# One transformer block: attention branches, gated merge, convolutional feed-forward, final gate

A Trainium2 kernel in Tile, and a series of changes to it. Each change is traced through the code, then its result is given.

The host packs every 128×128 weight block in the order `_plan` lists it, eight blocks to an item, and the kernel walks these items through `stream`. Most items are loaded into a `raw` tile (five slots) and split by the Scalar and Vector engines into a high and a low part in `hi` and `lo` (seven slots each), and TensorE forms three products per operand pair. Some groups use a seven-product scheme: two packed items become four stream items, the middle two hold sums of weights, and `mixed` (`comb` in the gate groups) holds the matching sums of activations. Evacuations and other side work are queued with `defer`; each `tick` takes one new entry from `waiting` and runs the next stage of every running job. The order is written by hand under `manual_schedule`, while Tile supplies the semaphores and the waits for slots.

## The inputs

The reference program's inputs, by name, type and shape:

~~~text
x: float32 [1, 256, 2048]
p: float32 [1, 1, 256, 256]
g_mix_pre: float32 [1, 2048]
w_in: float32 [1, 2048, 10240]
w_branch_a: float32 [1, 512, 2048]
w_branch_b: float32 [1, 512, 2048]
w_out: float32 [1, 2048, 2048]
g_mix_post: float32 [1, 2048]
g_ffn_pre: float32 [1, 2048]
w_up: float32 [1, 2048, 11264]
conv_w: float32 [1, 3, 11264]
conv_b: float32 [1, 11264]
w_down: float32 [1, 5632, 2048]
g_ffn_post: float32 [1, 2048]
w_ple_in: float32 [1, 256, 2048]
w_ple_gate: float32 [1, 2048, 2048]
~~~

## The kernel

This version passes the check below. Parts that the changes do not touch are left out, as marked.

~~~python
import math
from contextlib import ExitStack
import concourse.bass as bass
import concourse.tile as tile
from concourse import mybir
from concourse._compat import with_exitstack
F32 = mybir.dt.float32
F32R = mybir.dt.float32r
AF = mybir.ActivationFunctionType
OP = mybir.AluOpType
PSUM = bass.MemoryType.PSUM
T = 256
D = 2048
KT = D // 128
DH = 128
NS = 4
NFF = 44
NQ = 4
QT = NFF // NQ
WA, WB = 12, 4
EPS = 1e-6
LNEXP = "natural_log_exp_and_others"
NEG = -1.0e30
NRAW = 5
NSPL = 7
FIRST = 4
HEAD = 7
EARLY = 8
WARM = 8
LATE = 2
PAIRS = 4
DROWS = 8
DSUM = (0, 3)
SETTLE = dict(even=8, turned=9)
TURNED = {("qk", s, 1): 3 for s in (2, 3)}
TURNED |= {("qk", 1, c): n for c, n in ((0, 1), (1, 2), (2, 2), (3, 2), (4, 3))}
STEPS = [(11, 15)] + [(1, 3, 3, 11, 11, 15)] * 3
PACE = {1: (1, 1, 2, 2), 2: (2,), 3: (2,)}
def _plan():
    plan = []
    def add(key, cols, nk, runs=None):
        plan.append((key, cols, runs or [list(range(nk))]))
    def paired(pairs):
        return [(4 * half + c, k) for a, b in pairs for half, k in ((0, a), (1, b), (0, b), (1, a)) for c in range(4)]
    def whole(ks):
        return [(c, k) for k in ks for c in range(8)]
    single = [[k] for k in range(KT)]
    q0 = {"q": (0, 3 * WA), "k": (WA, 3 * WA + WB), "v": (2 * WA, 3 * WA + 2 * WB)}
    def head(kind, s, c):
        return ("w_in", q0[kind][0] + c * NS + s if c < 3 else q0[kind][1] + s)
    for s in range(NS):
        qk = [head(kind, s, c) for kind in "qk" for c in range(4)]
        if s == 0:
            add("first", qk[:HEAD], KT, single)
        for c in range(HEAD if s == 0 else 0, 8):
            add(("qk", s, c), [qk[c]], KT)
        add(("v", s), [head("v", s, c) for c in range(4)], KT, single)
    o = 3 * (WA + WB)
    for j in range(0, KT, 4):
        gates = [[("w_in", o + kind * KT + n) for n in range(j, j + 4)] for kind in range(2)]
        if j == 0:
            add(("ga", j), gates[0], KT, single)
            add(("gb", j), gates[1], KT, single)
        else:
            order = paired([(p, p + 8) for p in range(PAIRS)]) + whole(_plain())
            plan.append((("gates", j), gates[0] + gates[1], order))
        add(("ba", j), [("w_branch_a", n) for n in range(j, j + 4)], NS, single[:NS])
        add(("bb", j), [("w_branch_b", n) for n in range(j, j + 4)], NS, single[:NS])
    add("out", [("w_out", j) for j in range(3)], KT, [list(range(KT - 4))] + single[KT - 4:])
    for j in range(3, KT):
        add(("out", j), [("w_out", j)], KT)
    e = [[("w_ple_in", j) for j in range(c, c + 4)] for c in range(0, KT, 4)]
    for c in range(2):
        add(("e", c), e[c], 2, single[:2])
    up = [("w_up", half * NFF + n) for n in range(NFF) for half in range(2)]
    add("up", up[:FIRST], KT, single)
    for q in range(NQ):
        for n in range(max(FIRST, q * 2 * QT), (q + 1) * 2 * QT):
            add(("up", n), [up[n]], KT)
        rows = list(range(q * QT, (q + 1) * QT))
        down = [("w_down", j) for j in range(KT)]
        add(("down", q, 8), down[8:12], 0, [[r] for r in rows])
        add("pad", down[:4], 0, [rows[:1]])
        plan.append((("pairs", "down", q), down[:8],
                     paired([(rows[r], rows[r + 1]) for r in range(0, DROWS, 2)]) + whole(rows[DROWS:])))
        add(("down", q, 12), down[12:], 0, [[r] for r in rows])
        add("pad", down[:4], 0, [rows[:1]])
    for c in range(2, 4):
        add(("e", c), e[c], 2, single[:2])
    pg = [("w_ple_gate", j) for j in range(KT)]
    add(("pg", 0), pg[:4], KT, single)
    plan.append((("pairs", "pg"), pg[4:12],
                 whole(range(8, 14)) + paired([(2 * p, 2 * p + 1) for p in range(PAIRS)]) + whole(range(14, KT))))
    add(("pg", 12), pg[12:], KT, single)
    return plan
def _pairs(group):
    key = group[0]
    if key[0] == "gates" or key[:2] == ("pairs", "pg"):
        return PAIRS
    return DROWS // 2 if key[0] == "pairs" else 0
def _plain():
    return [k for k in range(KT) if k % 8 >= PAIRS]
def _order(group):
    _, cols, runs = group
    if isinstance(runs[0], tuple):
        return runs
    return [(c, k) for run in runs for c in range(len(cols)) for k in run]
@with_exitstack
def hybrid_block_kernel(ctx: ExitStack, tc: tile.TileContext, head, gx, pT, convp, bias, masks, gains, w, out):
    nc = tc.nc
    PE, DVE, ACT = nc.tensor, nc.vector, nc.scalar
    keep = ctx.enter_context(tc.tile_pool(name="keep", bufs=1))
    wraw = ctx.enter_context(tc.tile_pool(name="wraw", bufs=NRAW))
    wsp = ctx.enter_context(tc.tile_pool(name="wsp", bufs=NSPL))
    tmp = ctx.enter_context(tc.tile_pool(name="tmp", bufs=1))
    ctx.enter_context(tc.manual_schedule())
    def f(ap):
        return ap.bitcast(F32)
    def scope(name, **kw):
        st = ExitStack()
        return st, st.enter_context(tc.tile_pool(name=name, bufs=1, reuse_waits="tile", **kw))
    NE = EARLY * HEAD // 8
    stream, used, sums_of, early_sums, short = [], 0, {}, [], []
    for g in _plan():
        if g[0] == "pad":
            short.append(used // 8)
        if _pairs(g):
            assert used % 8 == 0
            before = 6 if g[0][:2] == ("pairs", "pg") else 0
            while len(stream) < used // 8 + before + 2 * len(sums_of):
                stream.append(len(stream) - 2 * len(sums_of))
            for p in range(_pairs(g)):
                i, r = len(stream), len(stream) - 2 * len(sums_of)
                stream += [r, None, None, r + 1]
                sums_of[i] = i + 3
                if g[0][0] == "pairs" and p in DSUM:
                    early_sums.append(i)
        used += len(_order(g))
    while len(stream) < used // 8 + 2 * len(sums_of):
        stream.append(len(stream) - 2 * len(sums_of))
    NI = len(stream)
    sums = {i + 1 + n: (i, n) for i in sums_of for n in range(2)}
    part = {b for b in sums_of.values()}
    gate_sums = sorted(sums_of)[:3 * PAIRS]
    by_dma = {*gate_sums, *early_sums}
    place = {r: i for i, r in enumerate(stream) if r is not None}
    short = {place[r] for r in short}
    half_raw = {sums_of[i] for i in by_dma} | short
    part |= short
    gone = [0]
    for i, r in enumerate(stream):
        if i in sums:
            r = stream[sums[i][0]] if sums[i][1] else None
        gone.append(gone[-1] if r is None or i in sums_of else r + 1)
    assert place[NE] == NE
    raw, hi, lo = {}, {}, {}
    at = {"load": 0, "high": 0, "low": 0, "block": 0, "look": 0, "grow": 0, "hold": False}
    def load(i, a=0, b=1024):
        if i in half_raw:
            b = 512
        if i not in raw:
            raw[i] = wraw.tile([128, 1024], F32, name="raw")
        nc.sync.dma_start(raw[i][:, a:b], w[stream[i] - NE][:, a:b])
    first_block, lent = 0, []
    for g in _plan():
        if g[0][0] == "e":
            assert first_block % 8 == 0
            lent.append(place[first_block // 8])
        first_block += len(_order(g))
    def lend(half, acts):
        for n, i in enumerate(lent[2 * half:2 * half + 2]):
            k = KT // 2 + 4 * n
            hi[i], lo[i] = (acts[:, k + j:k + j + 2].rearrange("p a b -> p (a b)") for j in (0, 2))
    def reach(i):
        room = int(at["look"]) + 1
        while i < NI and (room > 0 or i in lent):
            room -= i not in lent
            i += 1
        return i - 1
    def high(i, a=0, b=1024, src=None):
        if i not in hi:
            hi[i] = wsp.tile([128, 1024], F32R, name="hi")
            lo[i] = wsp.tile([128, 1024], F32R, name="lo")
        if i in sums:
            for n, x in enumerate(weight_sums(i)):
                ACT.activation(hi[i][:, n * 512:(n + 1) * 512], x, AF.Copy)
            return
        if i in part:
            b = 512
        ACT.activation(hi[i][:, a:b], raw[i][:, a:b] if src is None else src, AF.Copy)
    def weight_sums(i):
        a, n = sums[i]
        w0, w1 = raw[a], raw[sums_of[a]]
        if i not in raw:
            if n == 0 or a in by_dma:
                x = mps["mp"].tile([128, 2, 512], F32, name="wsum", tag="wsum")
# ... lines 197 to 208 left out
    def add_ahead(*ms):
        for m in ms:
            if m < len(gate_sums):
                k = (4, 12, 0, 8)[m % PAIRS]
                sum_to(gate_sums[m], gh[:, G + k * T:G + (k + 4) * T])
    def sum_to(i, to):
        nc.sync.dma_start(to, w[stream[i] - NE])
        for c in (0, 512):
            nc.gpsimd.dma_start(to[:, c:c + 512], w[stream[i] + 1 - NE][:, 512:], accum_op=OP.add)
        raw[i + 1] = [to[:, :512], to[:, 512:]]
    def sum_early(start=False):
        if early_sums and (start or len(early_sums) != len(DSUM)):
            sum_to(early_sums.pop(0), mps["mp"].tile([128, 1024], F32, name="tsum", tag="tsum"))
    def low(i, a=0, b=1024, src=None):
        if i in sums:
# ... lines 224 to 226 left out
            if sums[i][1] and sums[i][0] in gate_sums:
                add_ahead(gate_sums.index(sums[i][0]) + PAIRS)
            elif sums[i][1] and sums[i][0] in by_dma:
                sum_early()
# ... lines 231 to 234 left out
    waiting, jobs, mps = [], [], {}
    def defer(*stages):
        waiting.append(list(stages))
    def due():
        if waiting:
            jobs.append(waiting.pop(0))
        now = [j.pop(0) for j in jobs]
        jobs[:] = [j for j in jobs if j]
        return now
# ... lines 244 to 250 left out
    def tick(i):
        now = due()
        for act, _ in now:
            act and act()
        before = at["high"]
        upto = -1 if at["hold"] else reach(i)
        at["look"] = min(at["look"] + at["grow"], NSPL - 1)
# ... lines 258 to 263 left out
        if not at["hold"]:
            lows(max(before, min(i + 2, at["high"])))
        for _, dve in now:
            late or dve and dve()
# ... lines 268 to 281 left out
    def item():
        h, l = block(8)
        return [(h[:, n:n + 512], l[:, n:n + 512]) for n in (0, 512)]
    plan = iter(_plan())
    def group(key):
        g = next(plan)
        assert g[0] == key, (g[0], key)
        k0, k1 = g[2][0][0], g[2][-1][-1]
        return [(c, k - k0, k == k0, k == k1) for c, k in _order(g)]
# ... lines 291 to 306 left out
    def mul1(ps, rhs, first, last):
        wh, wl = block()
        PE.matmul(ps, wh, rhs[:, :T], start=first, stop=False, skip_group_check=True)
        PE.matmul(ps, wh, rhs[:, T:], start=False, stop=False, skip_group_check=True)
        PE.matmul(ps, wl, rhs[:, :T], start=False, stop=last, skip_group_check=True)
    def mul3(ps, rhs, first=False):
        wh, wl = block()
        for n, (out, w, x) in enumerate(((ps[:, :T], wh, rhs[:, :T]), (ps[:, :T], wl, rhs[:, :T]),
                                         (ps[:, T:], wh, rhs[:, T:]))):
            PE.matmul(out, w, x, start=first and n == 0, stop=False, skip_group_check=True)
    banks = {"of": [], "n": 0}
    def bank():
        pool, bufs = banks["of"][banks["n"] % len(banks["of"])]
        banks["n"] += 1
        return pool.tile([128, 2 * T], F32, name="mm", bufs=bufs)
# ... lines 322 to 331 left out
    def both(ps, then):
        t1 = []
        def act():
            t1.append(tmp.tile([128, T], F32, name="t1", bufs=2))
            ACT.activation(t1[0], ps[:, T:], AF.Copy)
        def sum_to(out):
            DVE.tensor_tensor(out, ps[:, :T], t1[0], OP.add)
            return out
        return act, lambda: then(sum_to)
    def temp(name="s", bufs=4):
        return tmp.tile([128, T], F32, name=name, bufs=bufs)
    eps32 = keep.tile([128, 32], F32, name="epsb")
    epsb = eps32[:, :1]
    gh = keep.tile([128, 4 * KT + KT * T], F32, name="gh", tag="gh")
    g, h = gh[:, :4 * KT], gh[:, 4 * KT:].rearrange("p (k t) -> p k t", k=KT)
    u = keep.tile([128, KT, 2 * T], F32R, name="u", tag="u")
    yT = keep.tile([128, 2 * NS, 2 * T], F32R, name="yT", tag="acc")
    sq = keep.tile([128, 2, T], F32, name="sq")
    pTs = keep.tile([128, 2, 2 * T], F32R, name="pTs")
    ones = keep.tile([128, 128], F32R, name="ones")
    R = keep.tile([128, T], F32, name="R")
    cw = keep.tile([128, 2 * NFF, 4], F32, name="cw")
    Rc = keep.tile([128, 16], F32, name="Rc")
    def stats(t):
        return keep.tile([128, 8], F32, name=f"st{t}")
    for t in range(2):
        stats(t)
    def gain(n, k):
        return g[:, n * KT + k:n * KT + k + 1]
    def usplit(dst, k, src, gn=None, low=True):
        ACT.activation(dst[:, k, :T], src, AF.Copy, scale=1.0 if gn is None else gn)
        if low:
            ulow(dst, k, src, gn)
    def ulow(dst, k, src, gn=None):
        if gn is None:
            DVE.tensor_tensor(dst[:, k, T:], src, f(dst[:, k, :T]), OP.subtract)
        else:
            DVE.scalar_tensor_tensor(dst[:, k, T:], src, gn, f(dst[:, k, :T]), op0=OP.mult, op1=OP.subtract)
    def square(src):
        s2 = temp("t", 3)
        ACT.activation(s2, src, AF.Square)
        return s2
    def squares(src, k):
        if k < 2:
            return lambda: ACT.activation(sq[:, k], src[:, k], AF.Square), None
        s2 = []
        return (lambda: s2.append(square(src[:, k])),
                lambda: DVE.tensor_tensor(sq[:, k % 2], sq[:, k % 2], s2[0], OP.add))
    def squares2(src, ks):
        s2 = []
        def act():
            for k in ks:
                s2.append(sq if k == 0 else tmp.tile([128, 2, T], F32, name="s2", bufs=2))
                ACT.activation(s2[-1], src[:, k:k + 2], AF.Square)
        def dve():
            for k, t in zip(ks, s2):
                if k:
                    DVE.tensor_tensor(sq, sq, t, OP.add)
        return act, dve
    def rstd(ps):
        ln = tmp.tile([128, T], F32, name="ln")
        ACT.activation(ln, ps[:, :T], AF.Ln, scale=1.0 / D, bias=epsb)
        ms = tmp.tile([128, T], F32, name="ms")
        DVE.tensor_scalar(ms, ps[:, :T], 1.0 / D, EPS, op0=OP.mult, op1=OP.add)
        y = tmp.tile([128, T], F32, name="y")
# ... lines 397 to 400 left out
    def halves():
        sp = tmp.tile([128, 2 * T], F32R, name="sp", tag="s2", bufs=2)
# ... lines 403 to 406 left out
    def total(ps, sp):
        for n in range(2):
            PE.matmul(ps[:, :T], ones, sp[:, n * T:(n + 1) * T], start=n == 0, stop=n == 1)
        rstd(ps)
    Rq = tmp.tile([128, T], F32, name="Rq", tag="ms")
    H = T // 2
    Q, K, V, biases = {}, {}, {}, {}
    ACT.preload_act_table_set(LNEXP)
    NB = HEAD * 128
    G = 4 * KT
    hd_sc, hd = scope("hd")
    hd = hd.tile([128, G + EARLY * (T + NB)], F32, name="hd")
    first_in = hd[:, G:].rearrange("p (k c) -> p k c", k=EARLY)
    def pieces(k):
        cuts = {k * NB, (k + 1) * NB, *(c for c in range(0, EARLY * NB, 1024) if k * NB < c < (k + 1) * NB)}
        cuts = sorted(cuts | ({k * NB + 384} if k < 2 else set()))
        return [(a // 1024, a % 1024, (b - 1) % 1024 + 1, first_in[:, k, T + a - k * NB:T + b - k * NB])
                for a, b in zip(cuts, cuts[1:])]
    DVE.memset(f(ones), 1.0)
    DVE.memset(eps32, EPS)
    def early(k):
        o = G + k * (T + NB)
        cuts = [o if k else 0, o + T + 384, o + T + NB] if k < 2 else [o, o + T + NB]
        for c, d in zip(cuts, cuts[1:]):
            nc.sync.dma_start(hd[:, c:d], head[:, c:d])
    def inputs(a, b):
        nc.sync.dma_start(gh[:, G + a * T:G + b * T], gx[:, G + a * T:G + b * T])
# ... lines 434 to 443 left out
    pm1 = ctx.enter_context(tc.tile_pool(name="pm1", bufs=1, space=PSUM))
# ... lines 445 to 447 left out
    wide = pat.tile([128, 1024], F32, name="S")
    pss += [wide[:, :512], wide[:, 512:], pat.tile([128, 512], F32, name="po")]
    warm = pat.tile([128, 512], F32, name="z")
    def filler(n):
        for _ in range(n):
            PE.matmul(warm[:, :128], f(ones), f(ones), start=True, stop=True)
# ... lines 454 to 480 left out
    for c, k, first, last in todo:
        if c == 0:
            if k == EARLY:
                at["grow"] = 0.5
                defer(*[squares2(h, (j, j + 2)) for j in range(EARLY, KT, 4)])
            if EARLY - 2 <= k < KT - 2:
                usplit(u, k + 2, h[:, k + 2], hd[:, k + 2:k + 3])
# ... lines 488 to 490 left out
        if (c, k) == (3, KT - 2):
            total(pat.tile([128, 2 * T], F32, name="z"), sp)
# ... lines 493 to 507 left out
    mk = ab.tile([128, 4, 128], F32, name="mk")
    ident, keep01, neg = (mk[:, n] for n in range(3))
    tri = ab.tile([128, 128], F32R, name="tri")
    nc.sync.dma_start(mk, masks)
    nc.sync.dma_start(cw, convp)
    def qk_evac(s, c, ps):
        def then(sum_to):
            st, r = (Q, Rq) if c < 4 else (K, R)
            n = "q" if c < 4 else "k"
            if c % 4 == 0:
                st[s] = (ab.tile([128, 4, T], F32, name=n), ab.tile([128, 2, 640 if c < 4 else 896], F32R, name=n + "s"))
            DVE.tensor_tensor(st[s][0][:, c % 4], sum_to(temp()), r, OP.mult)
        def split(lo):
# ... lines 521 to 525 left out
            else:
                ACT.activation(to[0], x, AF.Copy)
        defer(both(ps, then), (lambda: split(False), lambda: split(True)))
    def split_at(x, gi):
        if x == "q":
            return (H, T, gi * H) if gi < 3 else (0, T, 3 * H)
        return (0, T, gi * T) if gi < 3 else (0, H, 3 * T)
# ... lines 533 to 536 left out
    qk_evac(0, HEAD, mm(("qk", 0, HEAD), u, ps=pat.tile([128, 512], F32, name="z")))
    defer((lambda: ACT.activation(tri, mk[:, 3], AF.Copy), None))
    pr = bank()
    for t in range(2):
# ... lines 541 to 544 left out
    def v_units(s):
        biases[s] = ab.tile([128, 1152], F32, name="bi")
# ... lines 547 to 559 left out
        V[s] = ab.tile([128, 2, 512], F32R, name="vs"), ab.tile([128, 512], F32, name="v")
# ... lines 561 to 563 left out
    def three(ps, w, x, first, last):
        for n, (i, j) in enumerate(((0, 0), (0, 1), (1, 0))):
            PE.matmul(ps, w[i], x[j], start=first and n == 0, stop=last and n == 2, skip_group_check=True)
    def attention(s):
        (q, qs), (k, ks) = Q[s], K[s]
        def part(x, gi, a, b):
            p, _, o = split_at(x, gi)
            return [(qs if x == "q" else ks)[:, i, o + a - p:o + b - p] for i in range(2)]
        bi = biases[s]
        P = []
        for t in range(2):
            n = 128 * (t + 1)
            ps = pat.tile([128, 1024], F32, name="S")
# ... lines 577 to 582 left out
            e = ab.tile([128, 3 * n], F32, name=f"e{t}")
# ... lines 584 to 591 left out
        ps = pat.tile([128, 512], F32, name="z")
        three(ps[:, :256], part("k", 3, 0, H), part("q", 3, 0, T), True, True)
        PE.matmul(ps[:, 256:384], k[:, 3, 128:], q[:, 3, 128:], start=False, stop=True, skip_group_check=True)
        z = ab.tile([128, 384], F32, name="z")
        l1 = ab.tile([128, 384], F32, name="l1")
# ... lines 597 to 603 left out
        l2 = ab.tile([128, 2, 384], F32R, name="l2", tag="l2")
# ... lines 605 to 608 left out
        def sums():
            ps = pat.tile([128, 512], F32, name="z")
# ... lines 611 to 618 left out
            z2.append(ab.tile([128, 2, T], F32R, name="z2", tag="l2"))
# ... lines 620 to 622 left out
        pt = [ab.tile([128, 2, 768], F32R, name="pt0"), ab.tile([128, 384], F32, name="pt1")]
        def turned(*kbs):
            for kb in kbs:
                ps = pat.tile([128, 1024], F32, name="S")
# ... lines 627 to 639 left out
        for b in range(2):
            ps = pat.tile([128, 512], F32, name="z" if b else "po")
# ... lines 642 to 674 left out
    for k in range(2):
        nc.sync.dma_start(pt[k], pT[:, k])
        defer((None, None), (None, None), (lambda k=k: usplit(pTs, k, pt[k], low=False), lambda k=k: ulow(pTs, k, pt[k])))
    def by_token(key, ps, src, at=()):
        assert next(plan)[0] == key
# ... lines 680 to 689 left out
    def gate(kind, ps):
        o = mp.tile([128, 2, 4 * 128], F32, name=kind, bufs=1 + (kind == "gb"))
        defer((lambda: [ACT.activation(o[:, t], ps[t], AF.Sigmoid, scale=Rc[:, t:t + 1]) for t in range(2)], None))
        return o
    def times(o, ps, then=None):
        def dve():
            for t in range(2):
                DVE.tensor_tensor(o[:, t], o[:, t], ps[t], OP.mult)
                then and DVE.tensor_tensor(o[:, t], o[:, t], then[:, t], OP.add)
        defer((None, dve))
    def turn_merged(j, o):
        ps = [bank() for _ in range(2)]
# ... lines 702 to 705 left out
        def part(low):
            for n in range(2):
# ... lines 708 to 710 left out
                else:
                    ACT.activation(to[:, :, :T], x, AF.Copy)
        defer((lambda: part(False), lambda: part(True)))
    idt = tmp.tile([128, 128], F32, name="idt", tag="ga", bufs=3)
    ACT.activation(idt, ident, AF.Copy)
# ... lines 716 to 721 left out
    def combine(p):
        ks, y = (p, p + 8), []
        def act():
            y.append(mp.tile([128, 6, 128], F32, name="comb"))
            for n, k in enumerate(ks):
                ACT.activation(y[0][:, 5 - n], h[:, k, :H], AF.Copy, scale=gain(0, k))
        def dve():
# ... lines 729 to 734 left out
            DVE.tensor_tensor(x[:, S4], x[:, S2], x[:, S4], OP.add)
            p == PAIRS - 1 and add_ahead(*range(2, PAIRS))
        def split(low):
            for n in range(5):
                if not low:
                    if not halves_of:
                        tag, bufs = spare.pop(0)
                        x = tmp.tile([128, 2, 1 + (tag == "s2"), 128], F32R, name="sp", tag=tag, bufs=bufs)
# ... lines 743 to 747 left out
        comb.append([])
        defer((act, dve), (lambda: split(False), lambda: split(True)))
    def three_wide(ps, x, w, first=False, last=False):
        for n, (i, j) in enumerate(((0, 0), (0, 1), (1, 0))):
            PE.matmul(ps, x[i], w[j], start=first and n == 0, stop=last and n == 2, skip_group_check=True)
    def gate_groups(j, merged):
# ... lines 754 to 756 left out
        def tokens(k, t):
            return [u[:, k, i * T + t * H:i * T + (t + 1) * H] for i in range(2)]
        for p in range(PAIRS):
            c = [[x[:, 0], x[:, 1]] for x in comb[p]]
            first, last = p == 0, p == PAIRS - 1
            w11, w22 = item()
            three_wide(P1, tokens(p, 0), w11, first, last)
            if last:
                ga = mp.tile([128, 2, 512], F32, name="ga")
# ... lines 766 to 775 left out
        gb = mp.tile([128, 2, 512], F32, name="gb", bufs=2)
        r = [Rc[:, t:t + 1] for t in range(2)]
        def add_to(to, ps, t, x, op=OP.add):
            DVE.scalar_tensor_tensor(to, ps, r[t], x, op0=OP.mult, op1=op)
        def sums_dve():
            add_to(gb[:, 0], P6, 0, ga[:, 0])
            add_to(gb[:, 1], P7, 0, gb[:, 0])
            add_to(ga[:, 1], P4, 0, gb[:, 1])
            for n in range(2):
                add_to(gb[:, n], P5, 0, gb[:, n], OP.subtract)
        defer((None, sums_dve))
        c = {(0, 0): P2, (0, 1): P3, (1, 0): bank(), (1, 1): bank()}
        ks = _plain()
# ... lines 789 to 795 left out
        def ends():
            for n, o in enumerate((ga, gb)):
                for t in range(2):
                    add_to(o[:, t], c[t, n], t, o[:, t])
        defer((None, ends), (lambda: [ACT.activation(o, o, AF.Sigmoid) for o in (ga, gb)], None))
        return ga, gb
    merged = None
    for j in range(0, KT, 4):
        if j:
            ga, gb = gate_groups(j, merged)
        else:
            for kind in ("ga", "gb"):
# ... lines 808 to 810 left out
                if kind == "ga":
# ... lines 812 to 820 left out
                    mg = mp.tile([128, KT, 2 * T], F32R, name="mg")
                    ga = gate("ga", ps)
                    rho = tmp.tile([128, H], F32, name="rho", tag="y")
                    DVE.reciprocal(rho, R[:, :H])
                    DVE.tensor_tensor(rho, rho, R[:, H:], OP.mult)
                    for p in range(PAIRS):
                        combine(p)
                    add_ahead(0, 1)
# ... lines 829 to 839 left out
    u2 = keep.tile([128, KT, 2 * T], F32R, name="u2", tag="u")
    lend(0, u2)
    ACT.preload_act_table_set(LNEXP)
    mix = keep.tile([128, KT, T], F32, name="mix", tag="acc")
# ... lines 844 to 853 left out
    def out_evac(j, ps):
        defer(both(ps, lambda sum_to: sum_to(mix[:, j])), squares(mix, j), scaled(mix, j, 1))
    def scaled(src, j, gi):
        return lambda: ACT.activation(src[:, j], src[:, j], AF.Copy, scale=gain(gi, j)), None
    def square_sum(last):
        DVE.tensor_tensor(sq[:, 0], sq[:, 0], sq[:, 1], OP.add)
        s2 = square(last)
        DVE.tensor_tensor(sq[:, 0], sq[:, 0], s2, OP.add)
# ... lines 862 to 886 left out
    def cut(src, k, t):
        return [src[:, k, i * T + t * H:i * T + (t + 1) * H] for i in range(2)]
    def turn(edst, src, dst):
# ... lines 890 to 896 left out
        def scale(n, a=0, b=2):
            if a == 0:
                ts[n] = tmp.tile([128, 2, T], F32, name="ts", tag="s2", bufs=2)
# ... lines 900 to 903 left out
        def add(n, a=0, b=2):
            k = 2 * n
            if b - a == 1:
                DVE.tensor_tensor(h[:, k + a], h[:, k + a], ts[n][:, a], OP.add)
            else:
                DVE.tensor_tensor(h[:, k:k + 2], h[:, k:k + 2], ts[n], OP.add)
            for k in range(k + a, k + b):
                usplit(dst, k, h[:, k], gn[k], low=False)
        def rest(k):
            ulow(dst, k, h[:, k], gn[k])
        def keep_e(n):
            c, t = divmod(n, 2)
            ACT.activation(edst[:, t, c * 512:(c + 1) * 512], pse[n], AF.Copy)
        def ahead():
            lows(at["high"])
            high(at["high"])
            at["high"] += 1
        keep_e(0)
        ahead()
        SINGLE = 4
# ... lines 924 to 950 left out
    hx = fp.tile([128, 2, D], F32, name="hx")
    idf = fp.tile([128, 128], F32, name="idf")
# ... lines 953 to 955 left out
    dram = ctx.enter_context(tc.tile_pool(name="dram", bufs=1, space=bass.MemoryType.DRAM))
    e0 = dram.tile([128, 2, D // 2], F32, name="e0")
    nc.sync.dma_start(e0, hx[:, :, :D // 2])
    sum_early()
    ff = keep.tile([128, 2, D], F32, name="ff", tag="acc")
    ft = fp.tile([128, QT, 2 * T], F32R, name="ft", tag="ft")
    cpad = fp.tile([128, 4, T + 2], F32, name="cpad", tag="cpad")
    DVE.memset(cpad[:, :, 0:2], 0.0)
    conv = {}
    def parts(n, k1, k2):
        y = []
        def sums():
            y.append(tmp.tile([128, 4, H], F32, name="y4", tag="s2", bufs=2))
# ... lines 969 to 972 left out
        def high():
            ACT.activation(mixed[:, n, 0], y[0], AF.Copy)
        def low():
            DVE.tensor_tensor(mixed[:, n, 1], y[0], f(mixed[:, n, 0]), OP.subtract)
        return sums, high, low
    def up_evac(n, ps):
        c = cpad[:, n % 4]
        y = conv[n] = tmp.tile([128, T], F32, name=f"cv{n % 2}", tag=("ga", "gb")[n % 2], bufs=LATE + 1)
# ... lines 981 to 983 left out
        def act2():
            if n % 2:
                ACT.activation(a, a, AF.Gelu_apprx_tanh)
            ACT.activation(y, c[:, 2:], AF.Identity, scale=cw[:, n, 2:3], bias=cw[:, n, 3:4])
        def dve2():
            DVE.scalar_tensor_tensor(y, c[:, 1:T + 1], cw[:, n, 1:2], y, op0=OP.mult, op1=OP.add)
            DVE.scalar_tensor_tensor(y, c[:, 0:T], cw[:, n, 0:1], y, op0=OP.mult, op1=OP.add)
            if n % 2:
                DVE.tensor_tensor(a, a, y, OP.mult)
        st = [(act_sum, dve_sum), (act2, dve2)]
        if n % 2:
            paired = t % 2 and t < DROWS
            sums, high, low = parts(t // 2, conv[n - 3], a) if paired else (None, None, None)
            def lower():
                ulow(ft, t, a)
                paired and sums()
            st.append((lambda: usplit(ft, t, a, low=False), lower))
            if paired:
                st.append((high, low))
        defer(*st)
    def home(c0):
        def go():
            pt = [bank() for _ in range(2)]
            for t in range(2):
                for k in range(4):
                    PE.transpose(pt[t][:, k * 128:(k + 1) * 128], h[:, c0 + k, t * H:(t + 1) * H], idf)
            defer((lambda: [ACT.activation(hx[:, t, c0 * 128:c0 * 128 + 512], pt[t], AF.Copy) for t in range(2)], None))
        return go
    def strassen(key, src, pairs, before, after, p1_to):
        assert next(plan)[0] == key
        bk = {}
        def add(name, x, w, last=False):
            first = name not in bk
            if first:
                bk[name] = bank()
            three_wide(bk[name], x, w, first, last)
        def plains(ks):
            for k in ks:
                w2 = item()
                for t in range(2):
                    for n in range(2):
                        add((t, n), cut(src, k, t), w2[n], k == after[-1])
        plains(before)
        for p, (k1, k2) in enumerate(pairs):
            last = p == len(pairs) - 1
            s = [[mixed[:, p, i, n] for i in range(2)] for n in range(4)]
            w11, w22 = item()
            add(1, cut(src, k1, 0), w11, last)
            if last:
                ACT.activation(p1_to, bk[1], AF.Copy)
            add((0, 1), s[3], w22)
            q, t3 = item()
            add(5, s[0], q, last)
            add(7, s[2], t3, last)
            t2, t4 = item()
            add((1, 0), cut(src, k2, 1), t4)
            add(6, s[1], t2, last)
            w21, _ = item()
            add((0, 0), cut(src, k2, 0), w21)
        yield bk
        plains(after)
        yield bk
    def quarter(c0):
        return {(t, n): ff[:, t, c0 + n * 512:c0 + (n + 1) * 512] for t in range(2) for n in range(2)}
    def join(o, bk):
        tt = DVE.tensor_tensor
        tt(o[0, 1], bk[6], o[0, 0], OP.add)
        tt(o[1, 0], bk[7], o[0, 1], OP.add)
        tt(o[1, 1], bk[5], o[1, 0], OP.subtract)
        tt(o[0, 1], bk[5], o[0, 1], OP.subtract)
    def join_to(o, bk, x):
        tt = DVE.tensor_tensor
        x2 = tmp.tile([128, 512], F32, name="x2", tag="s2", bufs=2)
# ... lines 1057 to 1064 left out
    def ends(o, bk):
        for at in ((0, 0), (0, 1), (1, 0), (1, 1)):
            DVE.tensor_tensor(o[at], o[at], bk[at], OP.add)
    def pad():
        assert next(plan)[0] == "pad"
        at["block"] += 4
# ... lines 1071 to 1085 left out
    def mid():
        total(bank(), sp)
        ACT.preload_act_table(AF.Gelu_apprx_tanh)
        for n, ps in enumerate(pss):
            up_evac(n, ps)
    at["grow"] = 1
    defer(*[squares2(h, (k, k + 2)) for k in range(0, KT, 4)])
    for n in range(FIRST, FIRST + 2):
        pss.append(mm(keys[n], u2, mid={3: home(8 * (n - FIRST)), 11: home(8 * (n - FIRST) + 4)}))
    flush()
    sp = halves()
    mixed = keep.tile([128, PAIRS, 2, 4, H], F32R, name="mixed", tag="gh")
    sm = tmp.tile([128, 2, 16], F32, name="sm", tag="ln")
    ss, base, ln, ms, y1, rs = sm[:, :, :4], sm[:, :, 4:5], sm[:, :, 5:6], sm[:, :, 6:7], sm[:, :, 7:8], sm[:, :, 8:9]
    def square_to(t, n):
        junk = tmp.tile([128, 512], F32, name="junk", tag="s2", bufs=2)
        ACT.activation(junk, ff[:, t, n * 512:(n + 1) * 512], AF.Square, accum_out=ss[:, t, n:n + 1])
    def weigh(t, n):
        o = ff[:, t, n * 512:(n + 1) * 512]
        DVE.tensor_tensor(o, o, g3[n // 2][:, n % 2 * 512:n % 2 * 512 + 512], OP.mult)
    def squared(ns):
        defer((lambda: [square_to(t, n) for n in ns for t in range(2)], lambda: [weigh(t, n) for n in ns for t in range(2)]))
    for q in range(NQ):
        for n in range(max(len(pss), q * 2 * QT), (q + 1) * 2 * QT):
# ... lines 1110 to 1113 left out
        if end:
            u3 = keep.tile([128, KT, 2 * T], F32R, name="u3", tag="u")
            lend(1, u3)
        def plain(c):
            ps = [bank() for _ in range(2)]
            def hold():
                lows(at["high"])
                at["hold"] = True
# ... lines 1122 to 1126 left out
            def evac(low, ps=ps, q=q, c=c):
                for t in range(2):
                    to = ff[:, t, c * 512:(c + 1) * 512]
                    if low == (q > 0):
                        if q == 0:
                            ACT.activation(to, ps[t], AF.Copy)
                        else:
                            DVE.tensor_tensor(to, to, ps[t], OP.add)
            defer((lambda: evac(False), lambda: evac(True)))
        plain(2)
        o = quarter(0)
        x = o[0, 0] if q == 0 else tmp.tile([128, 512], F32, name="x1", tag="s2", bufs=2)
        s = strassen(("pairs", "down", q), ft, [(r, r + 1) for r in range(0, DROWS, 2)], [], range(DROWS, QT), x)
        bk = next(s)
        defer((None, (lambda bk=bk, o=o: join(o, bk)) if q == 0 else lambda bk=bk, o=o, x=x: join_to(o, bk, x)))
        if end:
            g3 = []
            for n, name in enumerate(("wsum", "tsum")):
                g3.append(fp.tile([128, 1024], F32, name="g3", tag=name))
# ... lines 1146 to 1148 left out
        next(s)
        defer((None, lambda bk=bk, o=o: ends(o, bk)))
        if end:
            squared(range(2))
        ps = plain(3)
    flush()
    def small(t):
        DVE.scalar_tensor_tensor(ms[:, t], ss[:, t, 3:4], 1.0 / D, base[:, t], op0=OP.mult, op1=OP.add)
        DVE.scalar_tensor_tensor(ln[:, t], y1[:, t], -0.5, y1[:, t], op0=OP.mult, op1=OP.mult)
        DVE.tensor_tensor(ms[:, t], ms[:, t], ln[:, t], OP.mult)
        DVE.scalar_tensor_tensor(rs[:, t], ms[:, t], 1.5, y1[:, t], op0=OP.add, op1=OP.mult)
    def apply(a, b, ts=range(2)):
        for t in ts:
            DVE.scalar_tensor_tensor(hx[:, t, a:b], ff[:, t, a:b], rs[:, t], hx[:, t, a:b], op0=OP.mult, op1=OP.add)
# ... lines 1163 to 1173 left out
    ee = fp.tile([128, 2 * D + 3 * 512], F32, name="ee", tag="ft")
    xs = [ee[:, 2 * D + n * 512:2 * D + (n + 1) * 512] for n in range(3)]
    xs.append(fp.tile([128, 512], F32, name="xs", tag="cpad"))
    ee = ee[:, :2 * D].rearrange("p (t c) -> p t c", t=2)
    nc.sync.dma_start(ee[:, :, :D // 2], e0)
    turned = {}
    def turn_back(n):
        turned[n] = bank()
        for k in range(2):
            for t in range(2):
                a = (2 * n + k) * 128
                PE.transpose(turned[n][:, k * T + t * H:k * T + (t + 1) * H], hx[:, t, a:a + 128], idf)
    def high3(n):
        x, to = turned[n].rearrange("p (a b) -> p a b", a=2), u3[:, 2 * n:2 * n + 2]
        ACT.activation(to[:, :, :T], x, AF.Copy)
        if n < PAIRS:
            ACT.activation(xs[n], turned[n], AF.Copy)
    def low3(n):
        x, to = turned[n].rearrange("p (a b) -> p a b", a=2), u3[:, 2 * n:2 * n + 2]
        DVE.tensor_tensor(to[:, :, T:], x, f(to[:, :, :T]), OP.subtract)
    def mixture(n):
        x = xs[n]
        sums, high, low = parts(n, x[:, :T], x[:, T:])
        defer((None, sums), (high, low))
    def ahead():
        lows(at["high"])
        high(at["high"])
        at["high"] += 1
    pse = e_cols(1, lambda n: n == 6 and turn_back(0))
    apply(256, 512)
    turn_back(1)
    def keep_e(n):
        c, t = divmod(n, 2)
        ACT.activation(ee[:, t, D // 2 + c * 512:D // 2 + (c + 1) * 512], pse[n], AF.Copy)
    keep_e(0)
    keep_e(1)
    high3(0)
    low3(0)
    high3(1)
    low3(1)
    keep_e(2)
    weigh(0, 3)
    weigh(1, 3)
    sum_early(True)
    apply(512, 1024)
    ps = [bank() for _ in range(2)]
    assert next(plan)[0] == ("pg", 0)
    for k in range(KT):
        n = k // 2 + 2
        if k % 2 == 0 and 1 < k and n - 1 < KT // 2:
            turn_back(n - 1)
            high3(n - 1)
            low3(n - 1)
            k == 2 and keep_e(3)
            k in (2, 6) and apply(128 * (k + 6), 128 * (k + 6) + 512)
        if k % 2 and k < KT - 2:
            ahead()
        w2 = block(4)
        for t in range(2):
            three_wide(ps[t], cut(u3, k, t), w2, k == 0, k == KT - 1)
    at["hold"], at["look"], at["grow"] = False, 2, 1
    ACT.preload_act_table(AF.Sigmoid)
    def finish(spans):
        for t, a, b in spans:
            o = ff[:, t, a:b]
            DVE.tensor_tensor(o, o, ee[:, t, a:b], OP.mult)
            DVE.tensor_tensor(o, o, hx[:, t, a:b], OP.add)
            nc.sync.dma_start(out[:, t, a:b], o)
    def sigmoid(ps, c, ts=range(2)):
        for t in ts:
            ACT.activation(ff[:, t, c * 512:(c + 1) * 512], ps[t], AF.Sigmoid)
    defer((lambda ps=ps: sigmoid(ps, 0), None))
    for n in range(PAIRS):
        mixture(n)
    o = quarter(512)
    s = strassen(("pairs", "pg"), u3, [(2 * p, 2 * p + 1) for p in range(PAIRS)], range(8, 14), range(14, KT),
                 o[0, 0])
    bk = next(s)
    defer((None, lambda bk=bk, o=o: join(o, bk)))
    next(s)
    defer((None, lambda bk=bk, o=o: ends(o, bk)))
    defer((None, lambda: finish([(t, 0, 512) for t in range(2)])))
    for t in range(2):
        defer((lambda t=t: ACT.activation(ff[:, t, 512:1536], ff[:, t, 512:1536], AF.Sigmoid),
               lambda t=t: finish([(t, 512, 1536)])))
    ps = [bank() for _ in range(2)]
    four(("pg", 12), ps, u3)
    flush()
    sigmoid(ps, 3, [0])
    finish([(0, 1536, 2048)])
    for a in (1536, 1792):
        ACT.activation(ff[:, 1, a:a + 256], ps[1][:, a - 1536:a - 1536 + 256], AF.Sigmoid)
        finish([(1, a, a + 256)])
    fp_sc.close()
    pm_sc.close()
_OUT = (128, 2, D)
def _arrays(x, p, g_mix_pre, w_in, w_branch_a, w_branch_b, w_out, g_mix_post, g_ffn_pre, w_up, conv_w, conv_b,
            w_down, g_ffn_post, w_ple_in, w_ple_gate):
    import numpy as np
    a = {}
    cols = lambda t: np.ascontiguousarray(t.T.reshape(-1, 128, t.shape[0]).transpose(1, 0, 2))
    a["pT"] = cols(p[0, 0])
    per = lambda v: v.reshape(-1, 128).T
    a["gx"] = np.ascontiguousarray(np.concatenate(
        [per(v[0]) for v in (g_mix_pre, g_mix_post, g_ffn_pre, g_ffn_post)] + [cols(x[0]).reshape(128, -1)], 1))
    a["gains"] = np.ascontiguousarray(np.broadcast_to(g_ffn_post[0], (128, D)))
    pair = lambda v: np.ascontiguousarray(v.reshape(2, NFF, -1).transpose(1, 0, 2).reshape(2 * NFF, -1))
    taps = [pair(conv_w[0, j]) for j in range(3)] + [pair(conv_b[0])]
    a["convp"] = np.ascontiguousarray(np.stack(taps, 0).transpose(2, 1, 0))
    nh = 12
    slopes = np.exp2(-8.0 * np.arange(1, nh + 1, dtype=np.float32) / nh).astype(np.float32)
    dist = np.arange(T)[:, None] - np.arange(T)[None, :]
    bias = np.zeros((NS, 128, 1152), np.float32)
    for s in range(NS):
        parts = []
        for t in range(2):
            for gi, (win, dil) in enumerate(((128, 1), (512, 4), (2048, 16))):
                d = dist[t * 128:(t + 1) * 128, :128 * (t + 1)]
                ok = (d >= 0) & (d <= win) & (d % dil == 0)
                parts.append(np.where(ok, -slopes[gi * NS + s] * d.astype(np.float32), np.float32(NEG)))
        bias[s] = np.concatenate(parts, 1)
    a["bias"] = bias
    i, j = np.arange(128)[:, None], np.arange(128)[None, :]
    a["masks"] = np.ascontiguousarray(np.stack([
        i == j, i < j, np.where(i < j, 0.0, NEG), i >= j], 1).astype(np.float32))
    ws = {"w_in": w_in[0], "w_branch_a": w_branch_a[0], "w_branch_b": w_branch_b[0], "w_out": w_out[0],
          "w_up": w_up[0], "w_down": w_down[0], "w_ple_in": w_ple_in[0], "w_ple_gate": w_ple_gate[0]}
    where = [(group[1][c], k) for group in _plan() for c, k in _order(group)]
    packed = np.empty((len(where) // 8, 128, 8, 128), np.float32)
    for n, ((name, c), k) in enumerate(where):
        packed[n // 8, :, n % 8] = ws[name][k * 128:(k + 1) * 128, c * 128:(c + 1) * 128]
    w = packed.reshape(-1, 128, 1024)
    n = EARLY * HEAD // 8
    first = w[:n].transpose(1, 0, 2).reshape(128, EARLY, HEAD * 128)
    x0 = cols(x[0])[:, :EARLY]
    a["head"] = np.ascontiguousarray(np.concatenate(
        [a["gx"][:, :4 * KT], np.concatenate([x0, first], 2).reshape(128, -1)], 1))
    a["w"] = w[n:]
    return a
_ORDER = ["head", "gx", "pT", "convp", "bias", "masks", "gains", "w"]
def kernel(**inputs):
    import numpy as np
    import concourse.bacc as bacc
    from concourse.bass_utils import run_bass_kernel_spmd
    arrays = _arrays(**{k: np.asarray(v) for k, v in inputs.items()})
    nc = bacc.Bacc("TRN2", target_bir_lowering=False, num_devices=1, dynamic_dma_scratch_size=1024)
    args = [nc.dram_tensor(f"in_{n}", arrays[n].shape, F32, kind="ExternalInput").ap() for n in _ORDER]
    o = nc.dram_tensor("out_0", _OUT, F32, kind="ExternalOutput").ap()
# ... lines 1322 to 1327 left out
~~~

## The check

Each version is built for the chip and then run in the instruction-level simulator with its race detector on. The run must end, and the outputs must be finite and agree with the reference within bounds. A version can fail by a data race (a PSUM bank conflict among them), a semaphore race, a deadlock, NaN or inf, wrong values, a read of memory that it has not written, or a refusal by the build. The simulator fills memory that was never written with NaN and refuses most reads of bytes that still belong to an earlier tile. Tile gives a tile its slot at its first write; tiles of one tag take their slots in the order in which the code first writes them, while other ready work may be reordered; a deadlock over slots is found when the kernel is built.

## Change 1, to the kernel above

~~~diff
--- before.py
+++ after.py
@@ -126,7 +126,7 @@
             short.append(used // 8)
         if _pairs(g):
             assert used % 8 == 0
-            before = 6 if g[0][:2] == ("pairs", "pg") else 0
+            before = 4 if g[0][:2] == ("pairs", "pg") else 0
             while len(stream) < used // 8 + before + 2 * len(sums_of):
                 stream.append(len(stream) - 2 * len(sums_of))
             for p in range(_pairs(g)):
@@ -1233,6 +1233,8 @@
             three_wide(ps[t], cut(u3, k, t), w2, k == 0, k == KT - 1)
     at["hold"], at["look"], at["grow"] = False, 2, 1
     ACT.preload_act_table(AF.Sigmoid)
+    for n in range(PAIRS):
+        mixture(n)
     def finish(spans):
         for t, a, b in spans:
             o = ff[:, t, a:b]
@@ -1242,17 +1244,14 @@
     def sigmoid(ps, c, ts=range(2)):
         for t in ts:
             ACT.activation(ff[:, t, c * 512:(c + 1) * 512], ps[t], AF.Sigmoid)
-    defer((lambda ps=ps: sigmoid(ps, 0), None))
-    for n in range(PAIRS):
-        mixture(n)
+    defer((lambda ps=ps: sigmoid(ps, 0), lambda: finish([(t, 0, 512) for t in range(2)])))
     o = quarter(512)
-    s = strassen(("pairs", "pg"), u3, [(2 * p, 2 * p + 1) for p in range(PAIRS)], range(8, 14), range(14, KT),
+    s = strassen(("pairs", "pg"), u3, [(2 * p, 2 * p + 1) for p in range(PAIRS)], range(8, 12), range(12, KT),
                  o[0, 0])
     bk = next(s)
     defer((None, lambda bk=bk, o=o: join(o, bk)))
     next(s)
     defer((None, lambda bk=bk, o=o: ends(o, bk)))
-    defer((None, lambda: finish([(t, 0, 512) for t in range(2)])))
     for t in range(2):
         defer((lambda t=t: ACT.activation(ff[:, t, 512:1536], ff[:, t, 512:1536], AF.Sigmoid),
                lambda t=t: finish([(t, 512, 1536)])))
~~~

The change defers the four `mixture` calls before the first sigmoid, joins that sigmoid with its `finish`, sets `before` to 4, and passes `strassen` the ranges 8–12 and 12–KT. Two things are to be checked: whether `_plan` packs the `("pairs", "pg")` weights in the row order `strassen` consumes, and whether `sigmoid(ps, 0)` reads its banks before `bank()` needs them again.

`_plan` still lists `whole(range(8, 14))` before the pairs, so the group's packed items r0–r15 hold rows 8–13, eight pair items, then rows 14 and 15. `stream` with `before` at 4 and `strassen` with `range(8, 12)` both take r4 and r5 as pair 0. So `w11, w22 = item()` returns row 12's two halves, and `add(1, cut(src, k1, 0), w11, last)` multiplies row 0 of `u3` by the first of them. Pairs 1–3 get the weights packed for pairs 0–2, and rows 12 and 13 get r12 and r13, which hold rows 6 and 7. The packing does not match.

`due()` moves one entry per tick, so `sigmoid(ps, 0)`, behind four `mixture` entries, issues at the fifth tick, before pair 0's first product. Until then `ps` holds two banks and the four `(t, n)` names hold four, six of eight; `1`, `5`, `7` and `6` open afterwards. That place holds.

Since `stream` and `strassen` agree on which items are half filled, every byte read was written. The run ends with wrong products in columns 512–1535.

Verdict: it gives wrong values.

Result: the version gave wrong values.

~~~text
output 0 (1, 256, 2048): relative error 1.290e-01 (under 2e-2 is asked for); farthest at (0, 242, 1201): 2.936465263366699 for -0.17699745297431946
~~~

## Change 2, to the kernel above

~~~diff
--- before.py
+++ after.py
@@ -90,7 +90,7 @@
     pg = [("w_ple_gate", j) for j in range(KT)]
     add(("pg", 0), pg[:4], KT, single)
     plan.append((("pairs", "pg"), pg[4:12],
-                 whole(range(8, 14)) + paired([(2 * p, 2 * p + 1) for p in range(PAIRS)]) + whole(range(14, KT))))
+                 whole(range(8, 12)) + paired([(2 * p, 2 * p + 1) for p in range(PAIRS)]) + whole(range(12, KT))))
     add(("pg", 12), pg[12:], KT, single)
     return plan
 def _pairs(group):
@@ -126,7 +126,7 @@
             short.append(used // 8)
         if _pairs(g):
             assert used % 8 == 0
-            before = 6 if g[0][:2] == ("pairs", "pg") else 0
+            before = KT - 2 * PAIRS if g[0][:2] == ("pairs", "pg") else 0
             while len(stream) < used // 8 + before + 2 * len(sums_of):
                 stream.append(len(stream) - 2 * len(sums_of))
             for p in range(_pairs(g)):
@@ -1233,6 +1233,8 @@
             three_wide(ps[t], cut(u3, k, t), w2, k == 0, k == KT - 1)
     at["hold"], at["look"], at["grow"] = False, 2, 1
     ACT.preload_act_table(AF.Sigmoid)
+    for n in range(PAIRS):
+        mixture(n)
     def finish(spans):
         for t, a, b in spans:
             o = ff[:, t, a:b]
@@ -1242,17 +1244,14 @@
     def sigmoid(ps, c, ts=range(2)):
         for t in ts:
             ACT.activation(ff[:, t, c * 512:(c + 1) * 512], ps[t], AF.Sigmoid)
-    defer((lambda ps=ps: sigmoid(ps, 0), None))
-    for n in range(PAIRS):
-        mixture(n)
+    defer((lambda ps=ps: sigmoid(ps, 0), lambda: finish([(t, 0, 512) for t in range(2)])))
     o = quarter(512)
-    s = strassen(("pairs", "pg"), u3, [(2 * p, 2 * p + 1) for p in range(PAIRS)], range(8, 14), range(14, KT),
+    s = strassen(("pairs", "pg"), u3, [(2 * p, 2 * p + 1) for p in range(PAIRS)], range(8, 12), range(12, KT),
                  o[0, 0])
     bk = next(s)
     defer((None, lambda bk=bk, o=o: join(o, bk)))
     next(s)
     defer((None, lambda bk=bk, o=o: ends(o, bk)))
-    defer((None, lambda: finish([(t, 0, 512) for t in range(2)])))
     for t in range(2):
         defer((lambda t=t: ACT.activation(ff[:, t, 512:1536], ff[:, t, 512:1536], AF.Sigmoid),
                lambda t=t: finish([(t, 512, 1536)])))
~~~

The change splits the plain `pg` rows four and four around the pairs, sets `before` to `KT - 2 * PAIRS`, defers `mixture` ahead of the first sigmoid, and joins that sigmoid with its `finish`. Two things are to be checked: whether `mixed[:, p]` is written before pair `p` reads it, and whether `stream` places the pair items where `strassen` takes them.

Entry p of the new loop runs `sums` at tick p+1 and `(high, low)` at tick p+2, so `mixed[:, p]` is written at ticks 2–5. `strassen` takes four plain items first, so pair p starts at tick 5+4p: 5, 9, 13, 17. The sums are there in time.

`KT - 2 * PAIRS` is 8. Counting the group's items from 0, `stream` holds plain items 0–7 and pairs at 8, 12, 16 and 20, whose fourth items 11, 15, 19 and 23 enter `part`. `strassen` takes plain 0–3, pairs 4–19 and plain 20–23. Items 11, 15 and 19 still meet `w21, _ = item()`, which ignores the second half. Item 23 is taken as row 15, and `plains` multiplies by `w2[0]` and `w2[1]`.

For item 23, `if i in part:` set `b = 512`, so columns 512–1023 of its `hi` tile were never written; in that slot of the seven they still belong to an earlier `hi`. The product with `w2[1]` reads `hi` first and is refused. Pair 0 also takes plain items 5 and 6 for weight sums, but wrong values show only in finished outputs.

Verdict: it reads memory that it has not written, or goes out of bounds.

Result: the version read memory that it had not written, or went out of bounds.

~~~text
RuntimeError: Attempt to read data for sbuf tensor hi_13556 (id: 2229) accessed memory that's potentially conflicting with
  - hi_13470 (line 182, id: 2210)
~~~

## Change 3, to the kernel above

~~~diff
--- before.py
+++ after.py
@@ -90,7 +90,7 @@
     pg = [("w_ple_gate", j) for j in range(KT)]
     add(("pg", 0), pg[:4], KT, single)
     plan.append((("pairs", "pg"), pg[4:12],
-                 whole(range(8, 14)) + paired([(2 * p, 2 * p + 1) for p in range(PAIRS)]) + whole(range(14, KT))))
+                 whole(range(8, 12)) + paired([(2 * p, 2 * p + 1) for p in range(PAIRS)]) + whole(range(12, KT))))
     add(("pg", 12), pg[12:], KT, single)
     return plan
 def _pairs(group):
@@ -1233,6 +1233,8 @@
             three_wide(ps[t], cut(u3, k, t), w2, k == 0, k == KT - 1)
     at["hold"], at["look"], at["grow"] = False, 2, 1
     ACT.preload_act_table(AF.Sigmoid)
+    for n in range(PAIRS):
+        mixture(n)
     def finish(spans):
         for t, a, b in spans:
             o = ff[:, t, a:b]
@@ -1242,17 +1244,14 @@
     def sigmoid(ps, c, ts=range(2)):
         for t in ts:
             ACT.activation(ff[:, t, c * 512:(c + 1) * 512], ps[t], AF.Sigmoid)
-    defer((lambda ps=ps: sigmoid(ps, 0), None))
-    for n in range(PAIRS):
-        mixture(n)
+    defer((lambda ps=ps: sigmoid(ps, 0), lambda: finish([(t, 0, 512) for t in range(2)])))
     o = quarter(512)
-    s = strassen(("pairs", "pg"), u3, [(2 * p, 2 * p + 1) for p in range(PAIRS)], range(8, 14), range(14, KT),
+    s = strassen(("pairs", "pg"), u3, [(2 * p, 2 * p + 1) for p in range(PAIRS)], range(8, 12), range(12, KT),
                  o[0, 0])
     bk = next(s)
     defer((None, lambda bk=bk, o=o: join(o, bk)))
     next(s)
     defer((None, lambda bk=bk, o=o: ends(o, bk)))
-    defer((None, lambda: finish([(t, 0, 512) for t in range(2)])))
     for t in range(2):
         defer((lambda t=t: ACT.activation(ff[:, t, 512:1536], ff[:, t, 512:1536], AF.Sigmoid),
                lambda t=t: finish([(t, 512, 1536)])))
~~~

The change moves the `pg` pairs after four plain rows in `_plan` and `strassen`, defers `mixture` ahead of the first sigmoid, and joins that sigmoid with its `finish`. Two things are to be checked: whether `before` in the `stream` loop equals the plain items ahead of the pairs, and whether `sigmoid(ps, 0)` reads its banks before `bank()` needs them again.

Counting the group's items from 0, `before` stays 6, so `stream` has plain items 0–5 and pairs at 6, 10, 14 and 18, with fourth items 9, 13, 17 and 21 in `part`. `_plan` and `strassen` put four plain rows first, so `strassen` takes pair 0 from items 4–7 and pair 1 from items 8–11. Pair 1's second call, `q, t3 = item()`, therefore gets item 9. For that item `high` applies `if i in part:` and `b = 512`, so its `hi` tile is written in columns 0–511 only. `add(5, s[0], q, last)` reads that half; `add(7, s[2], t3, last)` reads columns 512–1023, which in this `wsp` slot still belong to an earlier `hi` tile. The counts differ by two.

`sigmoid(ps, 0)` waits behind four `mixture` entries and issues at the fifth tick. By then the two banks of `ps` and four `(t, n)` names fill six of eight, and name `1` opens after it. That place holds.

Pair 0 already takes plain item 5 for weight sums, a value fault visible only in outputs. The unwritten read stops the run before that.

Verdict: it reads memory that it has not written, or goes out of bounds.

Result: the version read memory that it had not written, or went out of bounds.

~~~text
RuntimeError: Attempt to read data for sbuf tensor hi_13372 (id: 2189) accessed memory that's potentially conflicting with
  - hi_13249 (line 182, id: 2165)
~~~

## Change 4, to the kernel above

~~~diff
--- before.py
+++ after.py
@@ -1233,6 +1233,8 @@
             three_wide(ps[t], cut(u3, k, t), w2, k == 0, k == KT - 1)
     at["hold"], at["look"], at["grow"] = False, 2, 1
     ACT.preload_act_table(AF.Sigmoid)
+    for n in range(PAIRS):
+        mixture(n)
     def finish(spans):
         for t, a, b in spans:
             o = ff[:, t, a:b]
~~~

The change adds a loop deferring `mixture(n)` for all pairs before `finish` is defined, and keeps the existing loop after the first sigmoid. Two things are to be checked: whether `mixed[:, p]` holds the right sums whenever pair `p` of `strassen` reads it, and whether `sigmoid(ps, 0)`, now queued behind four entries, reads its banks before `bank()` needs them again.

`waiting` now holds four `mixture` entries, the sigmoid, and four `mixture` entries again. Each tick admits one, so the first round writes `mixed[:, p]` by ticks 2–5. `strassen` takes six plain rows and starts pair p at tick 7+4p. The second round runs its `(high, low)` stages at ticks 7–10, and the one for pair 0 falls on the tick at which pair 0 starts. Both rounds read `xs[n]`, which only `high3` writes, before either loop, so the second stores the same values, and Tile orders each write against the products that read the tile. Each `y4` tile lives from one tick to the next, so two `s2` buffers suffice. Pair `p` reads the right sums throughout.

The sigmoid issues at the fifth tick. Between `ps` and `strassen`, six `turn_back` banks are taken, and `high3` and `low3` read each in the same iteration. The plain rows open four names, making six of the eight banks the PSUM page of the Trainium skill gives. Name `1` opens at the seventh tick, so the sigmoid's read is issued first.

Verdict: it passes the check.

Result: the version passed the check.

## Change 5, to the kernel above

~~~diff
--- before.py
+++ after.py
@@ -90,7 +90,7 @@
     pg = [("w_ple_gate", j) for j in range(KT)]
     add(("pg", 0), pg[:4], KT, single)
     plan.append((("pairs", "pg"), pg[4:12],
-                 whole(range(8, 14)) + paired([(2 * p, 2 * p + 1) for p in range(PAIRS)]) + whole(range(14, KT))))
+                 whole(range(8, 12)) + paired([(2 * p, 2 * p + 1) for p in range(PAIRS)]) + whole(range(12, KT))))
     add(("pg", 12), pg[12:], KT, single)
     return plan
 def _pairs(group):
@@ -126,7 +126,7 @@
             short.append(used // 8)
         if _pairs(g):
             assert used % 8 == 0
-            before = 6 if g[0][:2] == ("pairs", "pg") else 0
+            before = 4 if g[0][:2] == ("pairs", "pg") else 0
             while len(stream) < used // 8 + before + 2 * len(sums_of):
                 stream.append(len(stream) - 2 * len(sums_of))
             for p in range(_pairs(g)):
@@ -1242,17 +1242,14 @@
     def sigmoid(ps, c, ts=range(2)):
         for t in ts:
             ACT.activation(ff[:, t, c * 512:(c + 1) * 512], ps[t], AF.Sigmoid)
-    defer((lambda ps=ps: sigmoid(ps, 0), None))
-    for n in range(PAIRS):
-        mixture(n)
+    defer((lambda ps=ps: sigmoid(ps, 0), lambda: finish([(t, 0, 512) for t in range(2)])))
     o = quarter(512)
-    s = strassen(("pairs", "pg"), u3, [(2 * p, 2 * p + 1) for p in range(PAIRS)], range(8, 14), range(14, KT),
+    s = strassen(("pairs", "pg"), u3, [(2 * p, 2 * p + 1) for p in range(PAIRS)], range(8, 12), range(12, KT),
                  o[0, 0])
     bk = next(s)
     defer((None, lambda bk=bk, o=o: join(o, bk)))
     next(s)
     defer((None, lambda bk=bk, o=o: ends(o, bk)))
-    defer((None, lambda: finish([(t, 0, 512) for t in range(2)])))
     for t in range(2):
         defer((lambda t=t: ACT.activation(ff[:, t, 512:1536], ff[:, t, 512:1536], AF.Sigmoid),
                lambda t=t: finish([(t, 512, 1536)])))
~~~

The change moves the `pg` pairs after four plain rows in `_plan`, `stream` and `strassen`, joins the first sigmoid with its `finish`, and removes the loop that defers `mixture`. Two things are to be checked: whether `_plan`, `before` and the `strassen` ranges agree on where the pairs start, and whether `mixed[:, p]` holds the sums of `u3`'s rows when pair `p` reads it.

The group's sixteen packed items are now rows 8–11, eight pair items and rows 12–15. With `before` at 4, `stream` lays out four plain items, sixteen for the pairs, since each adds `[r, None, None, r + 1]`, and four plain items. `strassen` with `range(8, 12)` and `range(12, KT)` takes 4, then four per pair, then 4: the same 24 in the same order. The three agree.

The stores to `mixed[:, n, 0]` and `mixed[:, n, 1]` stand in `parts`, which `up_evac` and `mixture` call. The diff deletes the loop holding the only calls of `mixture` and puts none elsewhere. So `mixed[:, p]` keeps what `parts(t // 2, conv[n - 3], a)` stored in the last feed-forward quarter. `strassen` reads it through `s = [[mixed[:, p, i, n] for i in range(2)] for n in range(4)]`, and multiplies feed-forward sums by gate weights under names `(0, 1)`, `5`, `7` and `6`.

Those bytes were written, so no read is refused. `join` and `ends` carry the foreign sums into columns 512–1535 of `ff`, and `finish` sends them to `out`: the values are wrong.

Verdict: it gives wrong values.

Result: the version gave wrong values.

~~~text
output 0 (1, 256, 2048): relative error 9.818e-02 (under 2e-2 is asked for); farthest at (0, 243, 901): 4.811439514160156 for 2.1947522163391113
~~~

## Change 6, to the kernel above

~~~diff
--- before.py
+++ after.py
@@ -90,7 +90,7 @@
     pg = [("w_ple_gate", j) for j in range(KT)]
     add(("pg", 0), pg[:4], KT, single)
     plan.append((("pairs", "pg"), pg[4:12],
-                 whole(range(8, 14)) + paired([(2 * p, 2 * p + 1) for p in range(PAIRS)]) + whole(range(14, KT))))
+                 whole(range(8, 12)) + paired([(2 * p, 2 * p + 1) for p in range(PAIRS)]) + whole(range(12, KT))))
     add(("pg", 12), pg[12:], KT, single)
     return plan
 def _pairs(group):
@@ -126,7 +126,7 @@
             short.append(used // 8)
         if _pairs(g):
             assert used % 8 == 0
-            before = 6 if g[0][:2] == ("pairs", "pg") else 0
+            before = 4 if g[0][:2] == ("pairs", "pg") else 0
             while len(stream) < used // 8 + before + 2 * len(sums_of):
                 stream.append(len(stream) - 2 * len(sums_of))
             for p in range(_pairs(g)):
@@ -1233,6 +1233,8 @@
             three_wide(ps[t], cut(u3, k, t), w2, k == 0, k == KT - 1)
     at["hold"], at["look"], at["grow"] = False, 2, 1
     ACT.preload_act_table(AF.Sigmoid)
+    for n in range(PAIRS):
+        mixture(n)
     def finish(spans):
         for t, a, b in spans:
             o = ff[:, t, a:b]
@@ -1242,17 +1244,14 @@
     def sigmoid(ps, c, ts=range(2)):
         for t in ts:
             ACT.activation(ff[:, t, c * 512:(c + 1) * 512], ps[t], AF.Sigmoid)
-    defer((lambda ps=ps: sigmoid(ps, 0), None))
-    for n in range(PAIRS):
-        mixture(n)
+    defer((lambda ps=ps: sigmoid(ps, 0), lambda: finish([(t, 0, 512) for t in range(2)])))
     o = quarter(512)
-    s = strassen(("pairs", "pg"), u3, [(2 * p, 2 * p + 1) for p in range(PAIRS)], range(8, 14), range(14, KT),
+    s = strassen(("pairs", "pg"), u3, [(2 * p, 2 * p + 1) for p in range(PAIRS)], range(8, 12), range(12, KT),
                  o[0, 0])
     bk = next(s)
     defer((None, lambda bk=bk, o=o: join(o, bk)))
     next(s)
     defer((None, lambda bk=bk, o=o: ends(o, bk)))
-    defer((None, lambda: finish([(t, 0, 512) for t in range(2)])))
     for t in range(2):
         defer((lambda t=t: ACT.activation(ff[:, t, 512:1536], ff[:, t, 512:1536], AF.Sigmoid),
                lambda t=t: finish([(t, 512, 1536)])))
~~~

The change moves the `pg` pairs after four plain rows in `_plan`, `stream` and `strassen`, defers `mixture` ahead of the first sigmoid, and joins that sigmoid with its `finish`. Two things are to be checked: whether `_plan`, `before` and the `strassen` ranges agree on where the pairs start, and whether `sigmoid(ps, 0)` reads its banks before `bank()` needs them again.

`_plan` packs rows 8–11, then two items per pair for rows 0–7, then rows 12–15. `stream` adds `before` = 4 plain items, then `[r, None, None, r + 1]` for each of four pairs, then the remaining four. `strassen` takes items 0–3 as rows 8–11, 4–19 as pairs and 20–23 as rows 12–15. The half-written fourth items 7, 11, 15 and 19 meet `w21, _ = item()`, which uses only the first half. All three counts agree.

`due()` admits one entry per tick. The four `mixture` entries finish `mixed[:, p]` at ticks 2–5, and pair p starts at tick 5+4p, after its sums. `sigmoid(ps, 0)` comes fifth, and `tick` issues it ahead of pair 0's first product. By then `ps` holds two banks and the `(t, n)` names four, out of eight, while the six `turn_back` banks taken since `ps` were already read by `high3` and `low3`. Names `1`, `5`, `7` and `6` open after the sigmoid, so their products wait on reads already queued. Its `finish` follows as the same entry's Vector stage, so `ff` is written before it is used.

Verdict: it passes the check.

Result: the version passed the check.
